# A change to a kernel

A Trainium2 kernel in Tile. Each change is traced through the code before it is run; then its result is given, and at the end why.

## The inputs

From the reference program:

~~~python
D_MODEL = 2048
BATCH = 1
SEQ = 512
DEPTH = 2
MEM_TOKENS = 256
EPS = 1e-6
ROPE_THETA = 10000.0
Q_BLOCK = 128
MLA_HEADS = D_MODEL // 256
QK_NOPE_DIM = 128
QK_ROPE_DIM = 64
QK_HEAD_DIM = QK_NOPE_DIM + QK_ROPE_DIM
V_HEAD_DIM = 128
Q_LORA_RANK = D_MODEL // 4
KV_LORA_RANK = D_MODEL // 8
MLA_WIDTH = MLA_HEADS * V_HEAD_DIM
CONV_WIDTH = D_MODEL // 4
CONV_K = 3
MEM_HEADS = 4
MEM_HEAD_DIM = D_MODEL // 16
MEM_WIDTH = MEM_HEADS * MEM_HEAD_DIM
MIX_WIDTH = MLA_WIDTH + CONV_WIDTH + MEM_WIDTH
IN_SPLITS = (Q_LORA_RANK, KV_LORA_RANK, QK_ROPE_DIM, CONV_WIDTH, CONV_WIDTH, CONV_WIDTH, MEM_WIDTH, MIX_WIDTH)
IN_COLS = Q_LORA_RANK + KV_LORA_RANK + QK_ROPE_DIM + 3 * CONV_WIDTH + MEM_WIDTH + MIX_WIDTH
kernel_name = "hybrid_mla_shortconv_memory_encoder"
_drawn_inputs = setup_inputs
def setup_inputs(seed: int = 0) -> dict:
    key = jax.random.key(seed)
    ks = jax.random.split(key, 16)
    f32 = jnp.float32
    def w(k, shape, fan_in):
        return jax.random.normal(k, shape, f32) * (fan_in ** -0.5)
    def gain(k, shape):
        return 1.0 + 0.02 * jax.random.normal(k, shape, f32)
    x = jax.random.normal(ks[0], (BATCH, SEQ, D_MODEL), f32)
    mem = jax.random.normal(ks[1], (BATCH, MEM_TOKENS, D_MODEL), f32)
    offset = jax.random.randint(ks[2], (BATCH, 1), 0, 4096, dtype=jnp.int32)
    positions = (offset + jnp.arange(SEQ, dtype=jnp.int32)[None, :]).astype(jnp.int32)
    return {
        "x": x,
        "mem": mem,
        "positions": positions,
        "pre_norm_g": gain(ks[3], (DEPTH, D_MODEL)),
        "w_in": w(ks[4], (DEPTH, D_MODEL, IN_COLS), D_MODEL),
        "q_norm_g": gain(ks[5], (DEPTH, Q_LORA_RANK)),
        "w_uq": w(ks[6], (DEPTH, Q_LORA_RANK, MLA_HEADS * QK_HEAD_DIM), Q_LORA_RANK),
        "kv_norm_g": gain(ks[7], (DEPTH, KV_LORA_RANK)),
        "w_ukv": w(ks[8], (DEPTH, KV_LORA_RANK, MLA_HEADS * (QK_NOPE_DIM + V_HEAD_DIM)), KV_LORA_RANK),
        "conv_w": w(ks[9], (DEPTH, CONV_K, CONV_WIDTH), CONV_K),
        "mem_norm_g": gain(ks[10], (DEPTH, D_MODEL)),
        "w_mk": w(ks[11], (DEPTH, D_MODEL, MEM_WIDTH), D_MODEL),
        "w_mv": w(ks[12], (DEPTH, D_MODEL, MEM_WIDTH), D_MODEL),
        "w_o": w(ks[13], (DEPTH, MIX_WIDTH, D_MODEL), MIX_WIDTH),
        "post_norm_g": gain(ks[14], (DEPTH, D_MODEL)),
    }
def setup_inputs(seed=0):
    import zlib
    import numpy as np
    out = dict(_drawn_inputs(seed))
    spreads = {}
    factors = {'q_norm_g': 8.0, 'kv_norm_g': 8.0, 'mem_norm_g': 8.0}
    for name, (base, spread) in spreads.items():
        noise = np.random.default_rng([zlib.crc32(name.encode()), seed]).standard_normal(out[name].shape)
        drawn = base * np.exp(spread * noise) if base else spread * noise
        out[name] = __import__('jax').numpy.asarray(drawn.astype(out[name].dtype))
    for name, factor in factors.items():
        out[name] = (out[name] * factor).astype(out[name].dtype)
    return out
~~~

## The kernel

This version passes the check below. Parts that the changes do not touch are left out, as marked.

~~~python
import concourse.bass as bass
import concourse.tile as tile
from concourse import mybir
from concourse.masks import make_identity
F32 = mybir.dt.float32
F32R = mybir.dt.float32r
I32 = mybir.dt.int32
AF = mybir.ActivationFunctionType
ALU = mybir.AluOpType
AX = mybir.AxisListType
P = 128
D = 2048
S = 512
KT = D // P
NT = S // P
MT = 256
# ... lines 17 to 34 left out
def inv_two_pi_parts(n, bits=12):
# ... lines 36 to 39 left out
    for _ in range(n):
# ... lines 41 to 45 left out
        parts.append(float(part))
# ... lines 47 to 52 left out
class Unit:
    def __init__(self, key, loads=None, more=None, sums=(), then=(), place=None, alloc=None, gain=None, parts=1):
        self.key = key
        self.loads = loads or {}
        self.more = more
        self.sums, self.then = sums, then
        self.place = place
        self.alloc = alloc
        self.gain = gain
        self.parts = parts
class Program:
# ... lines 64 to 70 left out
    def begin_loads(self, n):
        def f():
            self.early = n
            self.load(n)
# ... lines 75 to 77 left out
    def add(self, fn, units=(), room=0.0, ahead=None):
        self.steps.append((list(units), fn, room, self.ahead if ahead is None else ahead))
    def defer(self, cost, fn):
        self.queue.append((cost, fn))
# ... lines 82 to 87 left out
    def run(self):
# ... lines 89 to 92 left out
        at = {"load": 0, "prep": 0}
        users = {}
        for c, u in enumerate(seq):
            users.setdefault(u.key, []).append(c)
        after = {a: b for cs in users.values() for a, b in zip(cs, cs[1:])}
# ... lines 98 to 107 left out
        def load(upto):
            upto = max(upto, self.early)
            while at["load"] < min(upto, len(seq)):
                u = seq[at["load"]]
                for key, srcs in u.loads.items():
                    t = u.place() if u.place else raw.tile([P, 1024], F32, tag="raw", name=f"wr{len(tiles)}")
                    off = 0
                    for src in srcs:
                        off = move(nc.sync, t, off, src)
                    tiles[key] = t[:, :off]
                at["load"] += 1
# ... lines 119 to 121 left out
        self.load = load
        def prep(upto):
            while at["prep"] < min(upto, len(seq)):
                c = at["prep"]
                load(c + 1)
                while first_more and first_more[0] <= c + self.more_ahead:
                    load(first_more[0] + 1)
# ... lines 129 to 135 left out
                if u.alloc is None:
                    hi = hip.tile([P, 1024], F32R, tag="wh", name=f"wh{c}")
                    lo = lop.tile([P, 1024], F32R, tag="wl", name=f"wl{c}")
                else:
                    hi, lo = u.alloc()
                if u.gain is None:
# ... lines 142 to 145 left out
                else:
                    gains = u.gain()
                    for k, g in enumerate(gains):
                        h = slice(k * (n // len(gains)), (k + 1) * (n // len(gains)))
                        nc.scalar.activation(hi[:, h], src[:, h], AF.Copy, scale=g)
                        nc.vector.scalar_tensor_tensor(lo[:, h], src[:, h], g, hi[:, h].bitcast(F32),
                                                       op0=ALU.mult, op1=ALU.subtract)
# ... lines 153 to 160 left out
        for units, fn, room, ahead in self.steps:
            n = len(units)
            if n:
                load(c + n + self.ahead + self.loads_ahead)
# ... lines 165 to 172 left out
def encoder(tc, x, xt, mem, memt, positions, columns, w_in, q_norm_g, w_uq, kv_norm_g, w_ukv,
# ... lines 174 to 176 left out
    depth = w_in.shape[0]
# ... lines 178 to 188 left out
    dram = pool("dram", space=bass.MemoryType.DRAM)
    pr = Program(nc, raw_p, hi_p, lo_p)
    add = pr.add
    G = {}
# ... lines 193 to 198 left out
    def slab(name, dt=F32):
        return slabs.tile([P, D], dt, tag="slab", name=nm(name))
# ... lines 201 to 212 left out
    def rsqrt_mean(ssq, n, w=1, more=EPS, on=None):
        ms = small(w, "ms")
        (on or nc.gpsimd).tensor_scalar(ms, ssq, 1.0 / n, more, op0=ALU.mult, op1=ALU.add)
# ... lines 216 to 220 left out
    def setup():
# ... lines 222 to 231 left out
        G.update(ident=identr.bitcast(F32), identr=identr, mhalf=mhalf, junk=const.tile([P, 512], mybir.dt.bfloat16, name="junk"))
        n = KT * depth
        cols = const.tile([P, 2 * n + 12 * depth], F32, name="cols")
        nc.scalar.dma_start(cols, columns)
        for l in range(depth):
            G[f"g1_{l}"] = cols[:, l * KT:(l + 1) * KT]
            G[f"gm_{l}"] = cols[:, n + l * KT:n + (l + 1) * KT]
# ... lines 239 to 245 left out
    def tables():
        n = NT * HALF
        v = {}
        def begin():
            v["scr"] = slab("ropescr").rearrange("p (i n) -> p i n", n=n)
# ... lines 251 to 260 left out
        def term(hi, part):
            def g():
# ... lines 263 to 265 left out
                nc.vector.scalar_tensor_tensor(f, a, part, v["ti"], op0=ALU.mult, op1=ALU.subtract)
# ... lines 267 to 291 left out
        pr.defer(1.4, begin)
        for k in range(4, -1, -1):
            for hi in (False, True):
                pr.defer(0.8, term(hi, parts[k]))
        pr.defer(1.6, wave(0.0))
        pr.defer(1.8, wave(0.25))
    LEFT = {"P1": "A11", "P2": "A12", "P3": "S4", "P4": "A22", "P5": "S1", "P6": "S2", "P7": "S3"}
    class Left:
        def __init__(self, by_tokens):
            self.by_tokens = by_tokens
            self.ops = {}
        def split(self, name, p, src):
            t = self.ops[name, p] = slab(f"{name}{p}", F32R)
            c = src.shape[-1]
            split_to(t[:, :1024].rearrange("p (k c) -> p k c", c=c), t[:, 1024:].rearrange("p (k c) -> p k c", c=c), src)
        def there(self, name, kt, tt):
            return (name, tt if self.by_tokens else kt // 4) in self.ops
        def stationary(self, name, kt, tt):
            if self.by_tokens:
                t, o = self.ops[name, tt], kt * P
            else:
                t, o = self.ops[name, kt // 4], (kt % 4) * 256 + tt * P
            return t[:, o:o + P], t[:, 1024 + o:1024 + o + P]
    def combine(left, p, a11, a12, a21, a22):
        def put_off(fn, *args, **kw):
            pr.defer(1.2, lambda: fn(*args, **kw))
        def split(name, src):
            pr.defer(1.2, lambda: left.split(name, p, src))
        put_off(nc.vector.tensor_tensor, a22, a22, a21, op=ALU.subtract)
        split("S1", a22)
        put_off(nc.vector.scalar_tensor_tensor, a22, a22, -1.0, a11, op0=ALU.mult, op1=ALU.subtract)
# ... lines 323 to 327 left out
    def combine_turned(left, x):
        u = slab("sums").rearrange("p (a k c) -> p a k c", a=2, k=4)
# ... lines 330 to 332 left out
        def split(name, p, src):
            pr.defer(1.2, lambda: left.split(name, p, src))
        def negated(name, p, src):
            t = left.ops[name, p] = slab(f"{name}{p}", F32R)
            hi, lo = (t[:, o:o + 1024].rearrange("p (k c) -> p k c", k=4) for o in (0, 1024))
            nc.scalar.activation(hi, src, AF.Copy, scale=-1.0)
            nc.vector.scalar_tensor_tensor(lo, src, -1.0, hi.bitcast(F32), op0=ALU.mult, op1=ALU.subtract)
        def sum_of(o, a, b, op):
            pr.defer(1.2, lambda: nc.vector.tensor_tensor(o, a, b, op=op))
# ... lines 342 to 348 left out
        for p in two:
            pr.defer(1.2, lambda p=p: negated("S2", p, u[:, p]))
# ... lines 351 to 365 left out
    def group(left, key, w, block, slot, passes, final, hold=None, by_two=False, direct=None):
# ... lines 367 to 371 left out
        def place():
            if len(kept) % 2 == 0:
                kept.append(slab("B12"))
                return kept[-1][:, :1024]
            kept.append(None)
            return kept[-2][:, 1024:]
        def unit(q, c):
            def of(name, loads=(), more=None, sums=(), then=(), **kw):
                at = {"B11": (0, 0), "B12": (0, 1), "B21": (1, 0), "B22": (1, 1)}
                k = lambda n: (key, n, c)
                return Unit(k(name), {k(to): [block(*at[n], c)] for to, n in loads}, more and block(*at[more], c),
                            [(k(a), k(b)) for a, b in sums], [(k(a), k(b)) for a, b in then], **kw)
            if q == "P1":
                return of("P1" if apart else "T", [("P1" if apart else "T", "B11")])
            if q == "P2":
                return of("P2", [("P2", "B21")])
            if q == "P4":
                return of("T", more="B21", alloc=hold)
            if late:
                return {"P5": lambda: of("T", [("B12", "B12")], sums=[("T", "B12")], place=place),
                        "P6": lambda: of("T", [("B22", "B22")], sums=[("T", "B22")]),
                        "P3": lambda: of("B22", then=[("B12", "B22")]),
                        "P7": lambda: of("B12")}[q]()
            if passes is STEADY and q == "P5":
                return of("T", [("B12", "B12")], sums=[("T", "B12")])
            return {"P5": lambda: of("T", [("T", "B11")] if apart else [], more="B12"), "P6": lambda: of("T", more="B22"),
                    "P3": lambda: of("B22", [("B22", "B22")]), "P7": lambda: of("B22", more="B12")}[q]()
        plus = lambda o, a, b: nc.vector.tensor_tensor(o, a, b, op=ALU.add)
        def ended(q, tt):
# ... lines 401 to 429 left out
            elif q == "P7":
                if apart:
                    nc.vector.scalar_tensor_tensor(s[1, 1], ps, -1.0, s[1, 1], op0=ALU.mult, op1=ALU.subtract)
                    plus(s[1, 0], s[1, 0], ps)
                else:
                    nc.scalar.copy(s[1, 1], ps)
                    nc.vector.scalar_tensor_tensor(s[1, 1], s[1, 1], -1.0, s[1, 0], op0=ALU.mult, op1=ALU.subtract)
# ... lines 437 to 450 left out
        def products(q, c, tt, ops):
            hi, lo = (a.rearrange("p (j c) -> p j c", j=2) for a in ops)
            pr.until(lambda: left.there(LEFT[q], 2 * c, tt))
# ... lines 454 to 457 left out
        def step(q, c):
            def f(*ops):
                if c == 0:
                    banks_for(q)
                for tt in range(2):
                    products(q, c, tt, ops[0])
                    if c == 3:
                        ended(q, tt)
            return f
        def two(q, c):
            def f(*ops):
                banks_for(q)
                for tt in range(2):
                    for d in range(2):
                        products(q, c + d, tt, ops[d])
            return f
        def whole(q):
            def f(*ops):
                banks_for(q)
                for tt in range(2):
                    for c in range(4):
                        products(q, c, tt, ops[c])
# ... lines 480 to 489 left out
        for k, names in enumerate(passes):
            if names == ["P4"] and hold:
                out.append([(whole("P4"), [unit("P4", c) for c in range(4)], 4.0)])
                continue
            steps = [(step(q, c), [unit(q, c)], room(q, c)) for c in range(4) for q in names]
            if names == ["P7"] and hold:
                steps[1:] = [s + (4,) for s in steps[1:]]
            if by_two and k == 0:
                steps[:2] = [(two(names[0], 0), [unit(names[0], c) for c in range(2)], 0.0, 1)]
            out.append(steps)
        return out
    def turned_load(h, g):
        X = G["X"][h][g] = slab("X").rearrange("p (k c) -> p k c", c=256)
        nc.sync.dma_start(X.rearrange("p k c -> p (k c)"), xt[h, g])
    def row_load(key, src, t):
        def f():
            G[key, t] = slab("rows")
            nc.sync.dma_start(G[key, t], src[t * P:(t + 1) * P, :])
        return f
    def row_squares(key, t, ssq):
        def f():
            rows = G.pop((key, t))
            if t % 2 == 0:
                G[key, "ssq"] = small(NT, "ssq4")
            nc.scalar.activation(rows, rows, AF.Square, accum_out=G[key, "ssq"][:, t % 2:t % 2 + 1])
            if t % 2:
                ms = G.pop((key, "ssq"))[:, :2]
                nc.vector.tensor_scalar(ms, ms, 1.0 / D, EPS, op0=ALU.mult, op1=ALU.add)
                nc.gpsimd.tensor_tensor(ssq, ms, G["mhalf"][:, :2], op=ALU.pow)
        return f
    def factor_row(name, ps, r):
        row = G[name] = scrap("row", 256)
        wide = scrap("wide", 256).rearrange("p (t c) -> p t c", c=P)
        nc.vector.tensor_copy(wide, r.rearrange("p (t o) -> p t o", o=1).broadcast_to([P, 2, P]))
        for t in range(2):
            nc.tensor.transpose(ps[:, t * P:(t + 1) * P], wide[:, t], G["ident"])
        nc.vector.tensor_copy(row, ps[:, :256])
    def turned_gain(h, g, a):
# ... lines 528 to 533 stand in the diff
        nc.vector.tensor_tensor(X, X, r, op=ALU.mult)
    def transpose_rows(l, t, src, quarters=range(4), on=None):
        if quarters[0] == 0:
            G[f"hT{t}"] = slab("hT").rearrange("p (k c) -> p k c", c=P)
        hT = G[f"hT{t}"]
        g = G[f"g1_{l}"].rearrange("p (k o) -> p k o", o=1)
        for q in quarters:
            ps = bank("hps")
            for j in range(4):
                nc.tensor.transpose(ps[:, j * P:(j + 1) * P], src[:, (4 * q + j) * P:(4 * q + j + 1) * P], G["ident"])
            if (on or (nc.vector if t < 2 else nc.scalar)) is nc.vector:
                nc.vector.tensor_tensor(hT[:, 4 * q:4 * q + 4, :], ps.rearrange("p (j c) -> p j c", j=4),
                                        g[:, 4 * q:4 * q + 4, :].broadcast_to([P, 4, P]), op=ALU.mult)
            else:
                for j in range(4):
                    nc.scalar.activation(hT[:, 4 * q + j, :], ps[:, j * P:(j + 1) * P], AF.Copy,
                                         scale=g[:, 4 * q + j, :])
    def left_half(tt, halves=(0, 1)):
        hT = G[f"hT{tt}"]
        for h in halves:
            G["left"].split(("A11", "A12")[h], tt, hT[:, 8 * h:8 * h + 8, :])
    def right_half(tt):
        a, b = G.pop(f"hT{tt}"), G.pop(f"hT{tt + 2}")
        left = G["left"]
        pr.defer(1.2, lambda: left.split("A22", tt, b[:, 8:, :]))
        combine(left, tt, a[:, :8, :], a[:, 8:, :], b[:, :8, :], b[:, 8:, :])
    def projection(l):
        def block(cols, w):
            def f(h, j, c):
                r = h * 1024 + c * 256
                return w_in[l, r:r + 256, cols[j]:cols[j] + w].rearrange("(a p) c -> p a c", p=P)
            return f
        C = {}
        def own(*names):
            def f():
                for n in names:
                    C[n] = slab(n).rearrange("p (t c) -> p t c", t=NT)
# ... lines 571 to 573 left out
        def fin_u(i, j, tt):
# ... lines 575 to 577 left out
            if C[key] == 2:
                nc.vector.tensor_tensor(C["gc"][:, t, :], C["gc"][:, t, :], C["xi"][:, t, :], op=ALU.mult)
        def fin_g(i, j, tt):
# ... lines 581 to 585 left out
            if C[key] == 2:
                nc.vector.tensor_tensor(C["gb"][:, t, :], C["gb"][:, t, :], C["gg"][:, t, :], op=ALU.mult)
        def own_lat():
            two = [slab("lat") for _ in range(2)]
# ... lines 590 to 593 left out
        gs = [
# ... lines 595 to 601 left out
        return C, gs, owns
    def mem_kt(kt, sl=slice(None)):
        return tuple(t.rearrange("p (k c) -> p k c", c=256)[:, kt % 8, sl] for t in G["mT"][kt // 8])
    def mem_steps(l):
        def unit(name, w, kp):
            return Unit((name, l, kp), {(name, l, kp): [w[kp * 256:(kp + 1) * 256, :].rearrange("(a p) c -> p a c", p=P)]},
                        parts=2 if (name, l, kp) == ("mk", 0, 0) else 1)
        def turned(kp):
            def place():
                if kp % 4 == 0:
                    G.setdefault("mT", []).append((slab("mH", F32R), slab("mL", F32R)))
                return tuple(t[:, (kp % 4) * 512:(kp % 4 + 1) * 512] for t in G["mT"][kp // 4])
            return Unit(("mT", l, kp), {("mT", l, kp): [memt[:, 2 * kp:2 * kp + 2, :]]}, alloc=place,
                        gain=lambda: [G[f"gm_{l}"][:, 2 * kp + a:2 * kp + a + 1] for a in range(2)])
        def keys(kp):
            def f(*ops):
                wk = ops[-1]
                if kp == 0:
                    G["mk"] = [bank("mk") for _ in range(4)]
                    G["mv"] = [bank("mv") for _ in range(2)]
                kh, kl = (a.rearrange("p (j c) -> p j c", j=2) for a in wk)
                for j in range(2):
                    for i in range(4):
                        mm3(G["mk"][i][:, :MT], (kh[:, j, i * P:(i + 1) * P], kl[:, j, i * P:(i + 1) * P]),
                            mem_kt(2 * kp + j), kp == 0 and j == 0, kp == 7 and j == 1)
            return f
        def values(kp):
            def f(wv):
                vh, vl = (a.rearrange("p (j c) -> p j c", j=2) for a in wv)
                for t in range(2):
                    for j in range(2):
                        mm3(G["mv"][t], mem_kt(2 * kp + j, slice(t * P, (t + 1) * P)), (vh[:, j, :], vl[:, j, :]),
                            kp == 0 and j == 0, kp == 7 and j == 1)
                if kp == 7:
                    G.pop("mT")
            return f
        return [s for kp in range(8) for s in ((keys(kp), [turned(kp)] * (l == 0) + [unit("mk", w_mk[l], kp)], 0.8),
                                               (values(kp), [unit("mv", w_mv[l], kp)], 0.8))]
    def kept_away(n, l):
        d = G[n + "d"] = dram.tile([P, D], F32, name=f"{n}d{l}")
        nc.gpsimd.dma_start(d, G.pop(n).rearrange("p a b c -> p (a b c)").bitcast(F32))
    def values_out(l):
        vm = G["Vm"] = slab("Vm", F32R).rearrange("p (s t c) -> p s t c", s=2, t=2)
        for t in range(2):
            r = G["rm"][:, t:t + 1]
            nc.scalar.activation(vm[:, 0, t, :], G["mv"][t], AF.Copy, scale=r)
            nc.vector.scalar_tensor_tensor(vm[:, 1, t, :], G["mv"][t], r, vm[:, 0, t, :].bitcast(F32),
                                           op0=ALU.mult, op1=ALU.subtract)
        kept_away("Vm", l)
    def keys_out(l):
        km = G["Km"] = slab("Km", F32R).rearrange("p (s i c) -> p s i c", s=2, i=4)
        for i in range(4):
            ks = scrap("ks", MT)
            nc.vector.tensor_tensor(ks, G["mk"][i][:, :MT], G["rm_row"], op=ALU.mult)
# ... lines 656 to 670 stand in the diff
            nc.gpsimd.dma_start(two[i], G["mTd"][2 * h + i])
        G.setdefault("mT", []).append(two)
    def mem_fetch():
        for n, k in (("Km", 4), ("Vm", 2)):
            t = slab(n, F32R)
            nc.gpsimd.dma_start(t, G[n + "d"])
            G[n] = t.rearrange("p (s i c) -> p s i c", s=2, i=k)
    def turn4(view, j, dst=None):
        ps = bank("tps")
        for t in range(NT):
            nc.tensor.transpose(ps[:, t * P:(t + 1) * P], view(t)[:, j * P:(j + 1) * P], G["ident"])
        return ps
    def y_slab(k):
        if k not in G["ys"]:
            G["ys"][k] = slab("y").rearrange("p (j c) -> p j c", j=4)
        return G["ys"][k]
    def gate_turn(j, view, c):
        def f():
            ps = turn4(view, c)
            nc.scalar.activation(y_slab(j // 4)[:, j % 4, :], ps, AF.Silu)
        return f
    def conv_turn(l, c, C):
        def f():
            u = turn4(lambda t: C["gc"][:, t, :], c)
            y, w = y_slab(2)[:, c, :], G[f"cw{l}"]
            nc.vector.tensor_scalar_mul(y, u, w[:, 1, c:c + 1])
            nc.vector.scalar_tensor_tensor(y[:, 1:], u[:, :S - 1], w[:, 0, c:c + 1], y[:, 1:], op0=ALU.mult, op1=ALU.add)
            nc.vector.scalar_tensor_tensor(y[:, :S - 1], u[:, 1:], w[:, 2, c:c + 1], y[:, :S - 1],
                                           op0=ALU.mult, op1=ALU.add)
            g = turn4(lambda t: C["gb"][:, t, :], c)
            nc.vector.tensor_tensor(y, y, g, op=ALU.mult)
        return f
    def qm_turn(j, C):
        def f():
            if j == 0:
                G["Qm"] = tuple(slab(n, F32R).rearrange("p (i c) -> p i c", i=4) for n in ("QmH", "QmL"))
# ... lines 707 to 709 left out
            nc.vector.scalar_tensor_tensor(lo, ps, SC_MEM, hi.bitcast(F32), op0=ALU.mult, op1=ALU.subtract)
        return f
    def normalise(views, n, gain, by=None):
# ... lines 713 to 717 left out
        if by:
            nc.gpsimd.tensor_scalar(r, r, by, None, op0=ALU.mult)
        def times(t, v):
            return lambda: nc.vector.scalar_tensor_tensor(v, v, r[:, t:t + 1], gain, op0=ALU.mult, op1=ALU.mult)
        for t, v in enumerate(views):
            pr.defer(0.7, times(t, v))
# ... lines 724 to 727 left out
    def latents_begin(l, C):
# ... lines 729 to 732 left out
        pr.defer(0.0, lambda: G.update(normalised=l))
    def k_rope(C):
        m = scrap("kpm").rearrange("p (b t s i) -> p b t s i", b=2, t=NT, s=2)
        m1, m2 = m[:, 0], m[:, 1]
        for t in range(NT):
            kp = C["lat"][t][:, O_PE:O_PE + ROPE].rearrange("p (s i) -> p s i", s=2)
            nc.vector.tensor_tensor(m1[:, t], kp, G["cos2"][:, t], op=ALU.mult)
            for s in range(2):
                nc.vector.tensor_tensor(m2[:, t, s, :], kp[:, 1 - s, :], G["sin2"][:, t, s, :], op=ALU.mult)
# ... lines 742 to 749 left out
    def k_rope_turn():
        kab = slab("KAB", F32R)
# ... lines 752 to 757 left out
    def latent_turn(l, tag, j):
        def f():
            if j == 0:
                pr.until(lambda: G.get("normalised") == l)
                if tag == "cq":
                    G["cq"] = tuple(slab(n, F32R).rearrange("p (k c) -> p k c", c=S) for n in ("cqH", "cqL"))
                else:
                    both = slab("ckv", F32R).rearrange("p (s k c) -> p s k c", s=2, k=2)
# ... lines 766 to 771 left out
    def q_rope_steps(l):
        wl = w_uq[l].rearrange("(a p) (h c) -> p a h c", p=P, c=NOPE + ROPE)
        st = {}
        def unit(kp):
            return Unit(("qr", l, kp), {("qr", l, kp): [wl[:, 2 * kp + a, :, NOPE:] for a in range(2)]})
# ... lines 777 to 788 left out
        def rotate(t, sc):
# ... lines 790 to 793 left out
            for s in range(2):
                nc.vector.tensor_tensor(m1[:, :, s, :], q8[:, :, s, :],
                                        cos[:, s:s + 1, :].broadcast_to([P, HEADS, HALF]), op=ALU.mult)
                nc.vector.tensor_tensor(m2[:, :, s, :], q8[:, :, 1 - s, :],
                                        sin[:, s:s + 1, :].broadcast_to([P, HEADS, HALF]), op=ALU.mult)
            nc.vector.tensor_tensor(m1, m1, m2, op=ALU.add)
            return m1.rearrange("p h s i -> p h (s i)")
        def rot(t):
            def g():
                mr = rotate(t, raw_p.tile([P, 1024], F32, tag="raw", name=nm("rm")))
                qs = st["qs", t] = raw_p.tile([P, 1024], F32R, tag="raw", name=nm("qs")).rearrange(
                    "p (h s i) -> p h s i", h=HEADS, s=2)
                split_to(qs[:, :, 0, :], qs[:, :, 1, :], mr)
            return g
        def turn(t):
            def g():
                if t == 0:
                    G["QR"] = [slab("QR", F32R).rearrange("p (h c) -> p h c", c=S) for _ in range(2)]
# ... lines 812 to 820 left out
        return ([(products(kp), [unit(kp)]) for kp in range(2)], [(rot(t), []) for t in range(NT)],
                [(turn(t), []) for t in range(NT)])
    def qkv_steps(l, pair, st):
        wl = w_uq[l].rearrange("(a p) (h c) -> p a h c", p=P, c=NOPE + ROPE)
        wkv = w_ukv[l].rearrange("(a p) c -> p a c", p=P)
        qk, kk = ("uq", l, pair), ("ukv", l, pair)
        qu = Unit(qk, {qk: [wl[:, :, 2 * pair + i, :NOPE] for i in range(2)]})
        ku = Unit(kk, {kk: [wkv[:, :, pair * 512:(pair + 1) * 512]]})
        def two(name):
            return slab(name, F32R).rearrange("p (s i c) -> p s i c", s=2, i=2)
# ... lines 831 to 842 left out
        def fk(i):
            def g(*ch):
                if ch:
                    st["kw"] = tuple(a.rearrange("p (j c) -> p j c", j=2) for a in ch[0])
# ... lines 847 to 855 left out
        def fv(b):
            def g():
                if b == 0:
                    st["V"] = slab("V", F32R).rearrange("p (s k c) -> p s k c", s=2, k=NT)
# ... lines 860 to 871 left out
    def head_iters(j, rope, src, keys):
        kts = keys // P
        st = {}
        def score(t):
            def g():
# ... lines 877 to 885 left out
                nc.vector.tensor_reduce(nmax, ps, axis=AX.X, op=ALU.max, negate=True)
# ... lines 887 to 894 left out
        def trans(t):
            def g():
                if t % 2 == 0:
                    st["PT"] = slab("PT", F32R).rearrange("p (s k c) -> p s k c", s=2, k=4)
# ... lines 899 to 906 left out
        def av(b):
            def g():
# ... lines 909 to 915 left out
                if b == 1:
                    y = G["ys"][j // 4][:, j % 4, :]
                    nc.vector.tensor_tensor(y, st["o"], y, op=ALU.mult)
# ... lines 919 to 931 left out
            return ((Q[0][:, i], Q[1][:, i], K[:, 0, i], K[:, 1, i]),
                    (lambda k: V[:, 0, k, ds], lambda k: V[:, 1, k, ds]))
        return head_iters(12 + i, None, src, MT)
    def pipeline(its, between, alone):
        n = len(its)
        for k in range(max(n + 6, max(between) + 1)):
            if k < n:
                add(*its[k][0])
            for s in between.get(k, ()):
                add(*s)
            for b in range(n):
                if k == b + 3 - (b % 2 if alone <= b < n - 4 else 0):
                    add(its[b][1])
            if 0 <= k - 5 < n and its[k - 5][2]:
                add(its[k - 5][2])
    def spread(n, steps, start=0.0):
        out = {}
        for k, s in enumerate(steps):
            out.setdefault(int(n * start + k * n * (1 - start) / len(steps)), []).append(s)
        return out
    def mixer(l, C, gates, pair2, tail):
        prods, rot, turn = q_rope_steps(l)
        add(mem_fetch)
        put([(g, []) for g in gates[:4]], prods[:1], [(g, []) for g in gates[4:]], prods[1:])
        sts = [{} for _ in range(4)]
        qkv = qkv_steps(l, 0, sts[0])
        add(*rot[0])
        fill = []
        for t in range(NT):
            fill += [qkv[t]] + ([rot[t + 1]] if t + 1 < NT else []) + [turn[t]]
        its = [it for i in range(4) for it in mem_head(i)]
        m = len(its)
        between = spread(m, fill + qkv[4:])
        for pair in range(4):
            for i in range(2):
                its += mla_head(2 * pair + i, sts[pair])
# ... lines 968 to 973 stand in the diff
    def y_blocks(p):
        ys = G["ys"]
        a, b = ys[p], ys[2 + p]
        return a[:, :, :256], b[:, :, :256], a[:, :, 256:], b[:, :, 256:]
    def out_proj(l):
        last = l == depth - 1
        st = {"n": [0] * NT, "og": {}, "ssq": {}}
        def og(t):
            if t not in st["og"]:
                st["og"][t] = slab("og")
                st["ssq"][t] = small(4, f"ssqo{t}")
            return st["og"][t]
        def gains(g):
            def f():
                for j in range(2):
                    st["g", g, j] = scrap("g2")
                    nc.gpsimd.dma_start(st["g", g, j], post_norm_g[l, (2 * g + j) * 512:(2 * g + j + 1) * 512]
                                        .partition_broadcast(P))
            return f
        def block(g):
            def f(h, j, c):
                r = h * 1024 + c * 256
                k = (2 * g + j) * 512
                return w_o[l, r:r + 256, k:k + 512].rearrange("(a p) c -> p a c", p=P)
            return f
        def slot(g):
            return lambda i, j, tt: og(2 * i + tt)[:, (2 * g + j) * 512:(2 * g + j + 1) * 512]
        def factor(t):
            if last and t == NT - 1:
                st["r", t] = rsqrt_mean(st["ssq"][t][:, 2:3], D, more=st["pre"], on=nc.vector)
            else:
                tot = small(1, "tot2")
                nc.vector.tensor_reduce(tot, st["ssq"][t], axis=AX.X, op=ALU.add)
                st["r", t] = rsqrt_mean(tot, D, on=nc.vector)
        def fin(g):
            def f(i, j, tt, ps=None):
                t, k = 2 * i + tt, 2 * g + j
                cs = slice(k * 512, (k + 1) * 512)
                def scale():
# ... lines 1013 to 1018 left out
                    nc.vector.tensor_tensor(o, src, st["g", g, j], op=ALU.mult)
                    if last and t == NT - 1 and st["n"][t] == 3:
                        sums = st["ssq"][t]
                        pre = st["pre"] = small(1, "pre")
                        nc.vector.tensor_reduce(pre, sums[:, :2], axis=AX.X, op=ALU.add)
                        nc.vector.tensor_tensor(pre, pre, sums[:, 3:], op=ALU.add)
                        nc.vector.tensor_scalar(pre, pre, 1.0 / D, EPS, op0=ALU.mult, op1=ALU.add)
                    if st["n"][t] == 4:
                        residual(l, st, t)
                if ps is None:
                    pr.defer(0.7, scale)
                else:
                    if last and g == 1:
                        pr.until(lambda: st["n"][t] == 3)
                    scale()
            return f
        def fetch(t):
            def f():
                st.setdefault("x", {})[t] = slab("xr")
# ... lines 1038 to 1040 left out
        def hold():
            if hold_n[0] % 2 == 0:
                st["hold"] = slab("T4h", F32R), slab("T4l", F32R)
            k = hold_n[0] % 2
            hold_n[0] += 1
            return tuple(t[:, k * 1024:(k + 1) * 1024] for t in st["hold"])
# ... lines 1047 to 1050 left out
    def residual(l, st, t):
        last = l == depth - 1
        rows = slice(t * P, (t + 1) * P)
        og = st["og"][t]
        def part(c, n=1024):
            cs = slice(c, c + n)
            xt = st["x"][t]
            nc.vector.scalar_tensor_tensor(xt[:, cs], og[:, cs], st["r", t], xt[:, cs], op0=ALU.mult, op1=ALU.add)
# ... lines 1059 to 1062 left out
        def norm():
# ... lines 1064 to 1070 left out
            r = rsqrt_mean(tot, D, on=nc.vector)
# ... lines 1072 to 1075 left out
            pr.defer(0.6, scale)
        pr.defer(1.2, lambda: part(0))
        if last and t == NT - 1:
            pr.defer(0.7, lambda: part(1536, 512))
            pr.defer(0.7, lambda: part(1024, 512))
        else:
            pr.defer(1.2, lambda: part(1024))
        if not last:
            pr.defer(0.0, norm)
# ... lines 1085 to 1088 left out
    def put(*passes):
        for steps in passes:
            for s in steps:
                add(*s)
    def weave(steps, extra, every, n=1):
        out, extra = [], list(extra)
        for k, s in enumerate(steps):
            out.append(s)
# ... lines 1097 to 1099 left out
        return out + extra
    first = ExitStack()
    add(lambda: first.enter_context(tc.manual_schedule(
        engines={mybir.EngineType.DVE, mybir.EngineType.Activation})))
    add(setup)
    G["X"] = [[None, None], [None, None]]
    add(pr.begin_loads(5))
    add(row_load("x", x[0], 0))
    add(pr.begin_loads(8))
    add(row_load("x", x[0], 1))
    add(lambda: warm(37))
    G["src"], G["dst"] = x[0], None
    for l in range(depth):
        G["left"] = L = Left(l > 0)
        C, gs, owns = projection(l)
        def use(L=L):
            G["left"] = L
            G["ys"] = {}
        ms = mem_steps(l)
        if l == 0:
            add(use)
            both = const.tile([P, 6], F32, name="factors")
            rx, rm = both[:, :4], both[:, 4:]
            G["rm"] = rm
            def row_of(h):
                return lambda: factor_row(f"rx{h}", bank("fps"), rx[:, 2 * h:2 * h + 2])
            def left_part(h, g, p):
                return lambda: G["left"].split(("A11", "A12")[g], p, G["X"][h][g][:, 4 * p:4 * p + 4, :])
            def gain(h, g, a):
                return lambda: turned_gain(h, g, a)
            def scaled(h, g, p):
                return lambda: turned_scale(h, g, p)
            def load(h, g):
                return lambda: turned_load(h, g)
            xr = [(row_load("x", x[0], t), row_squares("x", t, rx[:, t - t % 2:t - t % 2 + 2])) for t in range(NT)]
            mr = [(row_load("m", mem[0], t), row_squares("m", t, rm)) for t in range(2)]
# ... lines 1136 to 1143 stand in the diff
                for f in beside.get(n, ()):
                    add(f)
        else:
            put(ms[:1])
            add(use)
            for n in range(8):
                t, h = n // 2, n % 2
                if h == 0:
                    add(lambda t=t: pr.until(lambda: f"hs{t}" in G))
                add(lambda t=t, h=h: transpose_rows(l, t, G[f"hs{t}"], (2 * h, 2 * h + 1)))
                if t < 2:
                    add(lambda t=t, h=h: left_half(t, (h,)))
                elif h:
                    add(lambda t=t: right_half(t - 2))
                put(ms[2 * n + 1:2 * n + 3])
                if n == 0:
                    add(lambda: mem_reload(1))
        (a, b), (a1, b1) = gs[0][:2], gs[1][:2]
        add(owns[0])
# ... lines 1163 to 1194 stand in the diff
                nc.gpsimd.dma_start(G["rm_row"], G["rmd"])
            add(row_back)
            put(a[:1])
            add(lambda: values_out(1))
            put(a[1:2])
            add(lambda: keys_out(1))
            put(a[2:])
        if l == 0:
            add(positions_load)
        else:
            put(b)
        add(owns[1])
        put(a1, b1)
        put(*gs[0][2:])
        if l == 0:
            add(tables)
        put(*gs[1][2:])
        add(owns[2])
        put(gs[2][0])
# ... lines 1214 to 1225 stand in the diff
        put(g4[:2])
        add(lambda l=l, C=C: latents_begin(l, C))
        put(g4[2:8])
        add(lambda C=C: k_rope(C))
        put(g4[8:16])
        lat = [latent_turn(l, "cq", j) for j in range(4)] + [latent_turn(l, "ckv", j) for j in range(2)] + [k_rope_turn]
        gm = lambda t, C=C: C["gm"][:, t, :]
        more = [(f, []) for f in lat + [qm_turn(j, C) for j in range(4)] + [gate_turn(12 + j, gm, j) for j in range(4)]]
        put(weave(g4[16:], more[:12], 2, 2))
        put(more[12:])
        gates = [gate_turn(j, lambda t, C=C, j=j: C["ga0" if j < 4 else "ga1"][:, t, :], j % 4) for j in range(8)]
        G["left"] = Y = Left(False)
        g0, g1, gains, fetch = out_proj(l)
        def low(p):
            return lambda: G["left"].split("A12", p, G["ys"][2 + p][:, :, :256])
        def use_y(Y=Y):
            G["left"] = Y
        def sums(p):
            def f():
                a, b = G["ys"][p], G["ys"][2 + p]
                left = G["left"]
                pr.defer(1.2, lambda: left.split("A11", p, a[:, :, :256]))
                pr.defer(1.2, lambda: left.split("A22", p, b[:, :, 256:]))
                combine(left, p, a[:, :, :256], b[:, :, :256], a[:, :, 256:], b[:, :, 256:])
# ... lines 1250 to 1255 stand in the diff
        put(*g0[1:])
        def route(l=l):
            if l == depth - 1:
                G["src"], G["dst"] = G["dst"], out[0]
            else:
                G["src"], G["dst"] = x[0], dram.tile([S, D], F32, name="xs")
        add(route)
        put(g1[1][:3])
        add(gains(1))
        put(g1[1][3:], g1[2][:3])
        for t in range(3):
            add(fetch(t))
            put(g1[2][3 * t + 3:3 * t + 6])
        if l + 1 < depth:
            add(lambda: mem_reload(0))
        put(g1[3][:1])
        add(fetch(3))
        put(g1[3][1:], g1[4])
        if l + 1 == depth:
            add(pr.settle)
    with tc.manual_schedule(engines={mybir.EngineType.PE, mybir.EngineType.SP, mybir.EngineType.Pool}):
        pr.run()
    es.close()
_INS = ["positions", "w_in", "q_norm_g", "w_uq", "kv_norm_g", "w_ukv", "w_mk", "w_mv", "w_o", "post_norm_g"]
def kernel(**inputs):
    import numpy as np
    import concourse.bacc as bacc
    from concourse.bass_utils import run_bass_kernel_spmd
    nc = bacc.Bacc("TRN2", target_bir_lowering=False, num_devices=1, dynamic_dma_scratch_size=2048)
    x, mem = np.asarray(inputs["x"]), np.asarray(inputs["mem"])
    columns = np.concatenate([np.asarray(inputs[n]).reshape(-1, P) for n in ("pre_norm_g", "mem_norm_g", "conv_w")]).T
    given = {n: np.asarray(inputs[n]) for n in _INS}
    given.update(
        x=x, mem=mem, columns=columns, inv_freq=np.array(INV_FREQ, np.float32),
        xt=x[0].T.reshape(2, 8, P, 2, 256).transpose(3, 0, 2, 1, 4).reshape(2, 2, P, D),
        memt=mem[0].T.reshape(KT, P, MT).transpose(1, 0, 2))
# ... lines 1292 to 1296 left out
    out = nc.dram_tensor("out_0_dram", (1, S, D), F32, kind="ExternalOutput").ap()
# ... lines 1298 to 1301 left out
~~~

## The check

Each version is built for the chip and then run in the instruction-level simulator with its race detector on. The run must end, and the outputs must be finite and agree with the reference within bounds. A version can fail by a data race, a semaphore race, a deadlock, NaN or inf, wrong values, a read of memory that it has not written, or a refusal by the build. The simulator fills memory that was never written with NaN and refuses most reads of bytes that still belong to an earlier tile. Tile gives a tile its slot at its first write; tiles of one tag take their slots in the order in which the code first writes them, while other ready work may be reordered; a deadlock over slots is found when the kernel is built.

## Change 1, to the kernel above

~~~diff
--- before.py
+++ after.py
@@ -528,6 +528,11 @@
         X = G["X"][h][g]
         for k in range(4 * a, 4 * a + 4):
             nc.scalar.activation(X[:, k, :], X[:, k, :], AF.Copy, scale=G["g1_0"][:, 8 * g + k:8 * g + k + 1])
+    def turned_both(h, g, ks):
+        X = G["X"][h][g]
+        for k in ks:
+            nc.vector.scalar_tensor_tensor(X[:, k, :], X[:, k, :], G["g1_0"][:, 8 * g + k:8 * g + k + 1], G[f"rx{h}"],
+                                           op0=ALU.mult, op1=ALU.mult)
     def turned_scale(h, g, p):
         X = G["X"][h][g][:, 4 * p:4 * p + 4, :]
         r = G[f"rx{h}"].rearrange("p (o c) -> p o c", o=1).broadcast_to([P, 4, 256])
@@ -656,15 +661,23 @@
             split_to(km[:, 0, i, :], km[:, 1, i, :], ks)
         kept_away("Km", l)
     def mem_turned_steps(l):
+        st = {}
+        def unit(q):
+            def place():
+                if q % 2 == 0:
+                    st["t"] = slab("mHL", F32R)
+                return tuple(st["t"][:, o:o + 512] for o in ((q % 2) * 512, 1024 + (q % 2) * 512))
+            return Unit(("mT", l, q), {("mT", l, q): [memt[:, 2 * q:2 * q + 2, :]]}, alloc=place,
+                        gain=lambda: [G[f"gm_{l}"][:, 2 * q + a:2 * q + a + 1] for a in range(2)])
         def step(q):
             def f(ops):
-                for i in range(2):
-                    nc.gpsimd.dma_start(G["mTd"][2 * (q // 2) + i, :, (q % 2) * 1024:(q % 2 + 1) * 1024],
-                                        ops[i].bitcast(F32))
+                if q % 2:
+                    c = (q % 4 - 1) * 512
+                    for i in range(2):
+                        nc.gpsimd.dma_start(G["mTd"][2 * (q // 4) + i, :, c:c + 1024],
+                                            st["t"][:, i * 1024:(i + 1) * 1024].bitcast(F32))
             return f
-        return [(step(q), [Unit(("mT", l, q), {("mT", l, q): [memt[:, 4 * q:4 * q + 4, :]]},
-                                gain=lambda q=q: [G[f"gm_{l}"][:, 4 * q + a:4 * q + a + 1] for a in range(4)])])
-                for q in range(4)]
+        return [(step(q), [unit(q)]) for q in range(8)]
     def mem_reload(h):
         two = slab("mH", F32R), slab("mL", F32R)
         for i in range(2):
@@ -968,6 +981,10 @@
             nxt = tail if pair == 3 else spread(6 if pair == 2 else 8, qkv_steps(l, pair + 1, sts[pair + 1]))
             if pair == 2:
                 nxt.update(pair2)
+            if pair < 2 and l + 1 < depth:
+                turned = turned if pair else mem_turned_steps(l + 1)
+                for k in range(4):
+                    nxt.setdefault(2 * k + 1, []).append(turned[4 * pair + k])
             for k, v in nxt.items():
                 between[m + 8 * pair + k] = v
         pipeline(its, between, m)
@@ -1136,8 +1153,8 @@
             beside = {
                 1: [load(0, 0)], 3: [xr[0][1], load(0, 1)], 5: [xr[1][1], mr[0][0]], 6: [mr[1][0]], 7: [gain(0, 0, 0)],
                 8: [gain(0, 0, 1), row_of(0)], 9: [scaled(0, 0, 0)], 10: [left_part(0, 0, 0), gain(0, 1, 0)],
-                11: [scaled(0, 0, 1), gain(0, 1, 1)], 12: [left_part(0, 0, 1)], 13: [scaled(0, 1, 0), mr[0][1], load(1, 0)],
-                14: [left_part(0, 1, 0)], 15: [scaled(0, 1, 1), mr[1][1], load(1, 1)],
+                11: [scaled(0, 0, 1), gain(0, 1, 1)], 12: [left_part(0, 0, 1)], 13: [scaled(0, 1, 0), mr[0][1], xr[2][0]],
+                14: [left_part(0, 1, 0)], 15: [scaled(0, 1, 1), mr[1][1], xr[3][0]],
             }
             for n in range(16):
                 put(ms[n:n + 1])
@@ -1163,32 +1180,29 @@
         if l == 0:
             put(a[:1])
             add(left_part(0, 1, 1))
-            add(xr[2][0])
+            add(load(1, 0))
             put(a[1:2])
+            add(load(1, 1))
+            put(a[2:3])
+            add(lambda: values_out(0))
+            add(xr[2][1])
+            put(a[3:])
             add(lambda: factor_row("rm_row", G["mk"][1][:, MT:], G["rm"]))
-            add(lambda: values_out(0))
             def row_away():
                 G["rmd"] = dram.tile([P, MT], F32, name="rmd")
                 nc.gpsimd.dma_start(G["rmd"], G["rm_row"])
             add(row_away)
-            add(xr[3][0])
-            put(a[2:3])
+            add(xr[3][1])
+            put(b[:1])
             add(lambda: keys_out(0))
-            put(a[3:])
             add(first.close)
-            put(b[:1])
-            add(xr[2][1])
             put(b[1:2])
-            add(xr[3][1])
-            for g in range(2):
-                for k in range(2):
-                    add(lambda g=g, k=k: pr.defer(0.0, gain(1, 1 - g, k)))
-            put(b[2:])
             add(row_of(1))
             for g in (1, 0):
-                for k in range(2):
-                    add(lambda g=g, k=k: pr.defer(1.2, scaled(1, g, k)))
+                for k in range(0, 8, 2):
+                    add(lambda g=g, k=k: pr.defer(1.0, lambda: turned_both(1, g, (k, k + 1))))
             add(lambda: pr.defer(0.0, lambda: combine_turned(G["left"], G["X"])))
+            put(b[2:])
         else:
             def row_back():
                 G["rm_row"] = scrap("row", 256)
@@ -1214,12 +1228,7 @@
         conv = [(conv_turn(l, c, C), []) for c in range(4)]
         put(weave(gs[2][1] + gs[2][2], conv, 2), *gs[2][3:])
         add(owns[3])
-        if l + 1 < depth:
-            add(lambda: G.update(mTd=dram.tile([4, P, D], F32, name="mTd")))
-            turned = mem_turned_steps(l + 1)
-            put(turned[:2], *gs[3], turned[2:])
-        else:
-            put(*gs[3])
+        put(*gs[3])
         add(owns[4])
         add(lambda l=l: latents_rows(l))
         g4 = [s for steps in gs[4] for s in steps]
@@ -1250,6 +1259,8 @@
             return f
         last_pair = {0: [(sums(0), []), g0[0][0]], 1: [g0[0][1]], 2: [g0[0][2]], 3: [g0[0][3]],
                      4: [g1[0][0]], 8: [g1[0][1]], 9: [g1[0][2]], 10: [g1[0][3]]}
+        if l + 1 < depth:
+            add(lambda: G.update(mTd=dram.tile([4, P, D], F32, name="mTd")))
         mixer(l, C, gates, {6: [(use_y, []), (low(0), [])], 7: [(low(1), [])]}, last_pair)
         add(sums(1))
         add(gains(0))
~~~

### Trace

1. Hunks in order.
 (a) `turned_both` is new: a VectorE multiply of X by a column of `g1_0` and the row `rx{h}`.
 (b) `mem_turned_steps` becomes eight units of 512 columns. Hi and lo go into one shared slab `mHL` held in `st["t"]`, and odd steps issue two DMAs to `mTd`.
 (c) `mixer` adds those steps to `nxt` for pairs 0 and 1.
 (d) `beside` swaps `load(1, 0)` and `load(1, 1)` for `xr[2][0]` and `xr[3][0]`.
 (e) The layer-0 opening is reordered: `values_out`, `factor_row`, `row_away`, `keys_out`, `first.close`, and the scaling of X half 1.
 (f) The turned steps leave the projection.
 (g) The `mTd` tile is now made before `mixer`.

2. Hunk (a). The operands are `X[:, k, :]` [P,256], the column `g1_0[:, 8*g+k]` [P,1] and `rx1` [P,256], all fp32 in SBUF from partition 0. The old code used `scale=G["g1_0"][:, 8 * g + k:8 * g + k + 1]` and then multiplied by r, so the product is the same. The loop is `for k in range(0, 8, 2)` with pairs (0,1), (2,3), (4,5), (6,7), for g = 1 then 0, so every k is covered once. `rx1` is written by `add(row_of(1))`, which stands above the loop, and rx columns 2 and 3 come from `xr[2][1]` and `xr[3][1]` above that. The outer lambda binds g and k as defaults, so the inner lambda sees the right values. In place at identical addresses, with two SBUF inputs starting in the same quadrant, the instruction is legal.

3. Hunk (d). Each `rows` slab is written in `beside` 13 and 15 and popped by `row_squares`, now after `put(a[2:3])` and `put(a[3:])`. X(1,0) and X(1,1) are loaded after `left_part(0, 1, 1)` and before `turned_both`. Both keys exist before use. The slab count is in omitted lines, so no sum can be formed.

4. Hunk (e), PSUM. Are mk and mv still intact when read? They are six held banks. `values_out(0)` reads `mv` before `put(a[3:])`. `factor_row("rm_row", G["mk"][1][:, MT:], ...)` transposes into columns 256 to 511 of a bank whose accumulation ended in `keys(7)`. The PSUM page says `first_mm` clears bits and leaves data, so columns 0 to 255 keep their values for `keys_out(0)`. `rm_row` is written before `keys_out(0)` reads it, with `put(b[:1])` in between. If a pass takes two banks, one for each tt, four mk banks plus two for a and two for b make eight. `banks_for` is left out.

5. Hunk (b), indices. For q = 1, `c = (1 % 4 - 1) * 512` = 0 and plane `2*(0)+i`; for q = 3, c = 1024; for q = 5, c = 0 in planes 2 and 3; for q = 7, c = 1024. Each DMA covers 1024 columns. Kt 2q and 2q+1 lie at `(kt % 8) * 256`: q = 1 gives kt 2 and 3 at 512 to 1023, the second half of the first DMA. That agrees with `mem_kt`. The hi halves lie at 0 and 512, the lo halves at 1024 and 1536, so `st["t"][:, i*1024:(i+1)*1024]` picks hi and lo properly. Two gains over n = 512 give 256 columns each, matching `memt[:, 2q:2q+2, :]`.

6. Hunk (b), the holder. Is `st["t"]`, read when step q runs, still the slab that units q-1 and q filled? `place` runs inside `prep`: `hi, lo = u.alloc()`. At even q it executes `st["t"] = slab("mHL", F32R)`. The step reads the name late and ignores its `ops`: `st["t"][:, i * 1024:(i + 1) * 1024]`. So the result depends on whether unit q+1 is prepared before step q runs.

7. How far does prep run ahead? A step carries `self.ahead if ahead is None else ahead`, and loads go to `c + n + self.ahead + self.loads_ahead`, so loads lead a preparation that itself leads by `ahead` units. The default value and the prep call (lines 64 to 70 and 165 to 172) are left out. Printed lines bear on the value: the two-unit step overrides it with `0.0, 1`, and the hold steps with `(4,)`. A step of two units lowered to 1 suggests a default of 2, so that 1+2 and 2+1 both fill three operand tiles. This is an inference, not a proof.

8. Order of units in `mixer`. `spread(8, qkv_steps(...))` places the qu and ku units of the next pair, and the turned steps are appended at iterations 1, 3, 5 and 7. With T for a turned unit, pair 0 has qu, T0, then T1, T2, T3, with ku somewhere after qu; pair 1 follows with its qu, then T4 and so on. Between T1 and T2 there is at most one unit, ku. Between T3 and T4 there is only qu, unless ku also falls late.

9. The run at step T1, ahead 2, T1 at index c. `prep` goes up to c + 3, exclusive, so c, c+1 and c+2 are prepared. T2 is at c+1 or c+2, so its `place` has already replaced `st["t"]`. If prep ran after the step's function instead, the unit before T1 would already have prepared two beyond itself: T1, and T2 where it is adjacent. With ahead 1 and prep before the function, the loss also occurs where T2 directly follows T1. Only a lead of 0, or a lead of 1 prepared late, would spare it.

10. What T1's DMA then reads. The name refers to the second `mHL` slab. Unit T2 wrote columns 0 to 511 and 1024 to 1535. Columns 512 to 1023 and 1536 to 2047 await T3, whose preparation is traced later if ku stands between T1 and T3. The DMA takes 0 to 1023 for i = 0. Tile orders a read after writes traced before it, and in that case no write traced before the read covers 512 to 1023 of this tile. Those bytes were then never written under this tile and belong to the slot's previous holder or to nothing. The simulator refuses such a read. Layer 0's T1 is the first place where the wrong slab is read.

11. Did other code share this hazard? The layer-0 `turned` unit appends to `G["mT"]` and reads by index through `mem_kt`, and `hold` returns slices that arrive as `ops`. Both stay correct under lookahead. The old step used `ops[i]`. Of these, only the new step looks up a name that a later preparation rebinds.

12. Hunks (c), (f), (g). `turned` is bound at pair 0 and reused at pair 1; indices 4*pair+k cover 0 to 7. `mTd` exists from the `add` before `mixer`, and `mem_reload(0)` comes after `g1[2]`, so the DRAM writes precede it in the trace. Extra slab pressure in the mixer is possible, but the slot count is not printed.

13. Weighing. Arithmetic, operands and the reordered opening hold as far as printed. The holder `st["t"]` is overwritten by preparation that leads the step, on any schedule, if the lead is two units. The forecast is a refused read of unwritten slab bytes by an `mTd` DMA. Remaining doubt lies in the omitted lead, and lesser risks are a slab deadlock or a pass with zero lead.

Verdict before the run: it reads memory that it has not written, or goes out of bounds (chance of passing: 27 in 100).

### Result

The version read memory that it had not written, or went out of bounds.

~~~text
RuntimeError: Attempt to read data for sbuf tensor mHL_372_4609 (id: 673) accessed memory that's potentially conflicting with
  - Vm_164_3704 (line 200, 
~~~

## Trying a fix

Steps 6, 9 and 10 found this fault. The message's mHL_372_4609 is likely T4's slab, read by T3's DMA before T5 fills its second quarter; Vm_164_3704, a slab made at line 200, is likely its slot's earlier holder. The message is cut there.

~~~diff
--- before.py
+++ after.py
@@ -666,6 +666,6 @@
             def place():
                 if q % 2 == 0:
-                    st["t"] = slab("mHL", F32R)
-                return tuple(st["t"][:, o:o + 512] for o in ((q % 2) * 512, 1024 + (q % 2) * 512))
+                    st[q // 2] = slab("mHL", F32R)
+                return tuple(st[q // 2][:, o:o + 512] for o in ((q % 2) * 512, 1024 + (q % 2) * 512))
             return Unit(("mT", l, q), {("mT", l, q): [memt[:, 2 * q:2 * q + 2, :]]}, alloc=place,
                         gain=lambda: [G[f"gm_{l}"][:, 2 * q + a:2 * q + a + 1] for a in range(2)])
@@ -676,5 +676,5 @@
                     for i in range(2):
                         nc.gpsimd.dma_start(G["mTd"][2 * (q // 4) + i, :, c:c + 1024],
-                                            st["t"][:, i * 1024:(i + 1) * 1024].bitcast(F32))
+                                            st[q // 2][:, i * 1024:(i + 1) * 1024].bitcast(F32))
             return f
         return [(step(q), [unit(q)]) for q in range(8)]
~~~

Units 2k and 2k+1 and the odd step now share entry k, so no later preparation can rename the slab that the DMA reads, and both halves are written by then. The number of slabs stays four. Each is now held until its own DMAs end, beside the next one, so a slab deadlock in the mixer is the main risk, with the unreached layer-1 reload behind it. A pass is more likely than not. Chance of passing: 80 in 100.

The patched version passed the check.

The pass confirms that keying the slab by pair removes the refused read, and that neither a slab deadlock nor a fault in layer 1's reload stood behind it; the patched version was not run on a chip. Which DMA failed stays unconfirmed. The patch cures the fault, adds no ordering of its own and gives up no part of the change. Its three edits act together and were not tested singly.

## Why change 1 failed

A step that runs after later units may have been prepared has to reach its buffer through something those preparations do not rebind. The rule comes from the code, a late lookup by name in `st`; the message reports its effect. Before the change the step read its own `ops[i]`, so no later preparation could redirect it.

A chip would be harmed too. The DMA would copy the wrong slab's contents, and the two chunks of the slab that the step should have read would never reach `mTd` under their own planes and columns, so layer 1's memory keys and values would be wrong. No run on a chip shows this (not run).

The trace in hindsight. The forecast was right, by the right cause. Steps 6 and 10 decided it; step 6 holds, as does step 9 for a lead of two units prepared before the step's function, while step 10's refusal at T1 would need ku between T1 and T3. The last sentence of step 9 is too strong, and so is "on any schedule" in step 13. If ku stands between T1 and T2, which step 8 allows, a lead of one prepared before the function, or a lead of two prepared after it, would spare T1 too. Step 7's lead of two units was inferred from `0.0, 1` and left-out lines; the result fits a preparation that leads the step, but does not say by how much. Step 8's place for ku rests on left-out lines as well, and step 4's bank count of eight on the unseen `banks_for`. The patched version keeps the reordered opening, the added mixer steps and the `mHL` slabs, so the slab deadlock left open in step 13 does not occur in it.

To carry over. Where a unit's allocation callback runs ahead of its step, check that the step reaches the buffer by an index or an argument of its own, not through one name that the next allocation overwrites.
